# A change to a kernel

A Trainium2 kernel in raw Bass. Each change is traced through the code before it is run; then its result is given, and at the end why.

## The inputs

From the reference program:

~~~python
D_MODEL = 1024
BATCH = 1
SEQ = 256
DEPTH = 1
HEAD_DIM = 64
DIL_GROUPS = ((128, 1), (512, 4), (2048, 16))
DIL_HEADS = 4
DIL_WIDTH = len(DIL_GROUPS) * DIL_HEADS * HEAD_DIM
DIL_OUT = DIL_HEADS * HEAD_DIM
SWA_Q_HEADS = 16
SWA_KV_HEADS = 2
SWA_REP = SWA_Q_HEADS // SWA_KV_HEADS
SWA_WINDOW = 128
SWA_Q_WIDTH = SWA_Q_HEADS * HEAD_DIM
SWA_KV_WIDTH = SWA_KV_HEADS * HEAD_DIM
N_ALIBI_HEADS = SWA_Q_HEADS + len(DIL_GROUPS) * DIL_HEADS
ATTN_BLOCK = 128
SPLIT_SIZES = (DIL_WIDTH, DIL_WIDTH, DIL_WIDTH, SWA_Q_WIDTH, SWA_KV_WIDTH, SWA_KV_WIDTH, D_MODEL, D_MODEL)
SPLIT_POINTS = tuple(sum(SPLIT_SIZES[:i + 1]) for i in range(len(SPLIT_SIZES) - 1))
IN_COLS = sum(SPLIT_SIZES)
N_EXPERTS = 32
TOP_K = 4
D_FF = 1024
SWIGLU_LIMIT = 7.0
SWIGLU_ALPHA = 1.702
MOE_BLOCK = 128
LN_EPS = 1e-5
DEEPNORM_ALPHA = (2 * DEPTH) ** 0.25
DEEPNORM_BETA = (8 * DEPTH) ** -0.25
NEG_INF = -1e30
DEPTH_2 = 2
GRID_W = 64
CTX_LEN = 256
N_MIXERS = 2
CHUNK = 128
A_HEADS = 8
def setup_inputs(seed=0):
    out = dict(first_inputs(seed))
    for name, value in second_inputs(seed + 1).items():
        if name != "x":
            out[name + "_2"] = value
    return out
def setup_inputs(seed=0):
    import zlib
    import numpy as np
    out = dict(_drawn_inputs(seed))
    spreads = {}
    factors = {'sinks': 4.695,
     'b_gate': 6.561,
     'b_up': 8.0,
     'b_down': 4.538,
     'ctx_2': 4.363,
     'c_ctx_2': 5.753,
     'b_mod_2': 4.662,
     'a_norm_g_2': 27.799,
     'a_norm_b_2': 30.034,
     'a_b_s_2': 35.668,
     'b_w_gate_2': 4.322,
     'b_gate_bias_2': 8.0,
     'b_gn_g_2': 64.0}
    for name, (base, spread) in spreads.items():
        noise = np.random.default_rng([zlib.crc32(name.encode()), seed]).standard_normal(out[name].shape)
        drawn = base * np.exp(spread * noise) if base else spread * noise
        out[name] = __import__('jax').numpy.asarray(drawn.astype(out[name].dtype))
    for name, factor in factors.items():
        out[name] = (out[name] * factor).astype(out[name].dtype)
    return out
~~~

## The kernel

This version passes the check below. Parts that the changes do not touch are left out, as marked.

~~~python
from contextlib import ExitStack
import numpy as np
import concourse.bass as bass
from concourse import mybir
F32 = mybir.dt.float32
U32 = mybir.dt.uint32
I32 = mybir.dt.int32
ALU = mybir.AluOpType
ACT = mybir.ActivationFunctionType
AX = mybir.AxisListType
P = 128
D = 1024
KT = D // P
T = 256
TT = T // P
HD = 64
EPS = 1e-5
DIL_HEADS, DIL_GROUPS, SWA_PAIRS = 4, 3, 8
N_SLOPES = 28
SLOPES = [float(np.float32(2.0 ** (-8.0 * (h + 1) / N_SLOPES))) for h in range(N_SLOPES)]
Q_A, K_A, Q_B, K_B, V_T, GATE = 0, 6, 12, 20, 21, 28
V_COLS = 896
N_IN = 11
ALPHA1 = 2.0 ** 0.25
FAR = -1e34
NE, TOPK, SLOTS = 32, 4, 64
PASSES = T // SLOTS
# ... lines 28 to 33 stand in the diff
LOWEST = -3.0e38
SLOT = KT * 512
NSLOT = 6
class Marks:
    def __init__(self, nc, ctx):
        self.nc, self.ctx, self.sems, self.n, self.spare = nc, ctx, {}, {}, []
    def __call__(self, name):
        if name not in self.sems:
            self.sems[name] = self.spare.pop() if self.spare else self.ctx.enter_context(self.nc.semaphore(name))
# ... lines 43 to 47 left out
            def _(sp):
                for name in names:
                    sp.sem_clear(self.sems[name])
# ... lines 51 to 53 left out
    def up(self, ins, name, by=1):
# ... lines 55 to 60 left out
    def __call__(self, ins, name=None):
# ... lines 62 to 64 left out
class Banks:
    def __init__(self, marks):
        self.marks, self.used = marks, [0] * 8
    def plan(self, names, banks):
        table = {}
        for i, name in enumerate(names):
            bank = banks[i % len(banks)]
            table[name] = (bank, self.used[bank])
            self.used[bank] += 1
        return table
    def wait_free(self, pe, where):
        bank, nth = where
        if nth:
            pe.wait_ge(self.marks(f"bank_free{bank}"), nth)
    def fill(self, ins, where):
        ins.then_inc(self.marks(f"bank_full{where[0]}"), 1)
    def wait_full(self, eng, where):
        eng.wait_ge(self.marks(f"bank_full{where[0]}"), where[1] + 1)
    def free(self, ins, where):
        ins.then_inc(self.marks(f"bank_free{where[0]}"), 1)
    def free_chained(self, eng, ins, where):
        ins.then_inc(self.marks(f"bank_free{where[0]}"), 1)
        eng.wait_ge(self.marks(f"bank_free{where[0]}"), where[1] + 1)
class Ring:
    def __init__(self, marks, mem, chunks):
        self.marks, self.mem, self.chunks, self.sent = marks, mem, chunks, 0
        self.at = {}
        for n, (name, _, _) in enumerate(chunks):
            self.at.setdefault(name, n)
    def load(self, sp, end):
        for n in range(self.sent, min(end, len(self.chunks))):
            slot, nth = n % NSLOT, n // NSLOT
            _, src, size = self.chunks[n]
            if nth:
                sp.wait_ge(self.marks(f"chunk_used{slot}"), nth)
            sp.dma_start(self.mem[:, slot, 0:size], src).then_inc(self.marks(f"chunk_in{slot}"), 16)
        self.sent = max(self.sent, min(end, len(self.chunks)))
    def upto(self, name, count):
        return self.at[name] + count + NSLOT
    def wait(self, pe, name, i=0):
        n = self.at[name] + i
        pe.wait_ge(self.marks(f"chunk_in{n % NSLOT}"), 16 * (n // NSLOT + 1))
        return self.mem[:, n % NSLOT, :].rearrange("p (k j) -> p k j", k=KT)
    def used(self, ins, name, i=0):
        ins.then_inc(self.marks(f"chunk_used{(self.at[name] + i) % NSLOT}"), 1)
def products(nc, out, pairs):
    for i, (lhs, rhs) in enumerate(pairs):
        last = nc.tensor.matmul(out, lhs, rhs, start=i == 0, stop=i == len(pairs) - 1)
    return last
class Memory:
    def __init__(self, nc, ctx):
        def sb(name, shape, dtype=F32):
            return ctx.enter_context(nc.sbuf_tensor("sb_" + name, shape, dtype))
        self.ring = sb("ring", [P, NSLOT, SLOT])
        self.arena = sb("arena", [P, 16384])
        self.H = sb("H", [P, 4, D])
        self.X = sb("X", [P, 4, D])
# ... lines 122 to 131 left out
        self.ps = ctx.enter_context(nc.psum_tensor("ps", [P, 8, 512], F32))
    def const(self, name):
        a, n = CONST_AT[name]
        return self.consts[:, a:a + n]
    def part(self, start, *dims):
        size = int(np.prod(dims))
        flat = self.arena[:, start:start + size]
        names = "abcd"[:len(dims)]
        if len(dims) == 1:
            return flat
        return flat.rearrange(f"p ({' '.join(names)}) -> p {' '.join(names)}",
                              **{n: d for n, d in zip(names, dims)})
# ... lines 144 to 165 left out
    for block, (at, nk) in enumerate(((0, 128), (128, 256))):
# ... lines 167 to 172 left out
def attention(nc, d, m, M, banks, ring):
# ... lines 174 to 179 left out
    rows = m.H[:, :, :].rearrange("p a b -> p (a b)")
    xT = rows[:, 0:2048].rearrange("p (k t) -> p k t", k=KT)
    sc = rows[:, 2048:2048 + 2 * 772].rearrange("p (u c) -> p u c", u=2)
    spare = m.X[:, 2:4, :].rearrange("p a b -> p (a b)")
    dist = spare[:, 0:1536].rearrange("p (k c) -> p k c", k=4)
    sinks = spare[:, 1536:1552]
    X = m.X
    ident = m.const("ident")
    units = [("dil", h, b) for b in range(TT) for h in range(DIL_HEADS)]
    units += [("swa", t, b) for b in range(TT) for t in range(SWA_PAIRS)]
    def blocks(unit):
        return (DIL_GROUPS if unit[0] == "dil" else 2), unit[2] + 1
# ... lines 192 to 201 stand in the diff
            ring.load(sp, 2)
# ... lines 203 to 208 stand in the diff
        def _(pe):
            pe.wait_ge(M("xT_in"), 16)
            def channel_tile(chunk, j, out):
                return products(nc, out, [(w[:, k, j * P:(j + 1) * P], xT[:, k, :]) for k in range(KT)])
            w = ring.wait(pe, "w_in", 0)
            for n in range(10):
                if n and n % 2 == 0:
                    w = ring.wait(pe, "w_in", n // 2)
# ... lines 217 to 221 left out
                if n % 2:
                    pe.wait_ge(M(f"bank_full{where[0]}"), where[1] + 1)
                    pe.sem_inc(M(f"chunk_used{(ring.at['w_in'] + n // 2) % NSLOT}"), 1)
            w = ring.wait(pe, "w_in", 5)
# ... lines 226 to 228 left out
            for i in range(4):
                t, piece = i % 2, i // 2
                if i == 2:
                    w = ring.wait(pe, "w_in", 6)
# ... lines 233 to 238 left out
                if t:
                    pe.wait_ge(M(f"bank_full{where[0]}"), where[1] + 1)
                    pe.sem_inc(M(f"chunk_used{(ring.at['w_in'] + 5 + piece) % NSLOT}"), 1)
            for n in range(8):
                if n % 2 == 0:
                    w = ring.wait(pe, "w_in", 7 + n // 2)
# ... lines 245 to 249 left out
                if n % 2:
                    pe.wait_ge(M(f"bank_full{where[0]}"), where[1] + 1)
                    pe.sem_inc(M(f"chunk_used{(ring.at['w_in'] + 7 + n // 2) % NSLOT}"), 1)
            def scores(u):
# ... lines 254 to 258 left out
                for g in range(blocks(units[u])[0]):
                    if kind == "dil":
                        rows_ = slice((h % 2) * HD, (h % 2) * HD + HD)
                        qt, kt = Q_A + 2 * g + h // 2, K_A + 2 * g + h // 2
                    else:
                        rows_ = slice(g * HD, (g + 1) * HD)
                        qt, kt = Q_B + h, K_B
                    at = g * nk if kind == "dil" else g * 512
# ... lines 267 to 275 stand in the diff
                n_seg, nb = blocks(unit)
                turned = m.ps[:, 4:6, :].rearrange("p a b -> p (a b)")
                pe.wait_ge(M("probs_ready"), u + 1)
                if u:
                    pe.wait_ge(M("probsT_ready"), u)
                stride = nb * P + (1 if unit[0] == "swa" else 0)
                for g in range(n_seg):
                    for kb in range(nb):
                        at = g * stride + kb * P
                        i = g * nb + kb
                        last = nc.tensor.transpose(turned[:, i * P:(i + 1) * P], sc[:, u % 2, at:at + P], ident)
# ... lines 287 to 292 stand in the diff
                kind, h, b = unit
                for g in range(n_seg):
                    for kb in range(nb):
                        i = g * nb + kb
                        if kind == "dil":
                            rows_ = slice((h % 2) * HD, (h % 2) * HD + HD)
                            col, start, stop = g * 256 + h * HD, i == 0, i == n_seg * nb - 1
                        else:
                            rows_ = slice(g * HD, (g + 1) * HD)
                            col, start, stop = 768 + g * HD, kb == 0, kb == nb - 1
# ... lines 303 to 305 left out
            wa = ring.wait(pe, "w_proj_a", 0)
            wa = ring.mem[:, ring.at["w_proj_a"] % NSLOT, 0:2048].rearrange("p (k j) -> p k j", k=2)
            pe.wait_ge(M("o_ready"), len(units))
            for i in range(KT):
                if i % 4 == 0:
                    wb = ring.wait(pe, "w_proj_b", i // 4)
# ... lines 312 to 318 left out
                if j == 3:
                    pe.wait_ge(M(f"bank_full{where[0]}"), where[1] + 1)
                    pe.sem_inc(M(f"chunk_used{(ring.at['w_proj_b'] + i // 4) % NSLOT}"), 1)
                    if i == KT - 1:
                        pe.sem_inc(M(f"chunk_used{ring.at['w_proj_a'] % NSLOT}"), 1)
            pe.wait_ge(M("merged_ready"), KT)
            for i in range(4):
                half, t = i // 2, i % 2
                w = ring.wait(pe, "w_out", half)
                where = gx["x", i]
                banks.wait_free(pe, where)
                last = products(nc, m.ps[:, where[0], :], [(gates[:, k, t * P:(t + 1) * P], w[:, k, :]) for k in range(KT)])
                banks.fill(last, where)
                if t:
                    pe.wait_ge(M(f"bank_full{where[0]}"), where[1] + 1)
# ... lines 334 to 339 stand in the diff
                is_q = n < 3 or n >= 6
                ins = nc.scalar.activation(qk[:, 2 * n:2 * n + 2, :].rearrange("p a b -> p (a b)"), m.ps[:, where[0], :],
                                           ACT.Copy, scale=HD ** -0.5 if is_q else 1.0)
                banks.free_chained(act, ins, where)
                act.sem_inc(M("qkv_ready"), 1)
            where = gp["kb", 0]
            banks.wait_full(act, where)
            banks.free_chained(act, nc.scalar.activation(qk[:, K_B, :], m.ps[:, where[0], 0:T], ACT.Copy), where)
            act.sem_inc(M("qkv_ready"), 1)
            for i in range(4):
# ... lines 350 to 354 left out
                act.sem_inc(M("qkv_ready"), 1)
            for n in range(8):
# ... lines 357 to 360 left out
                act.sem_inc(M("gates_ready"), 1)
            def exps(u):
# ... lines 363 to 366 left out
                for s in range(n):
                    part = sc[:, u % 2, s * width:(s + 1) * width]
                    ins = nc.scalar.activation(part, part, ACT.Exp, bias=m.stats[:, 4 + 2 * (u % 2) + s:5 + 2 * (u % 2) + s],
                                               accum_out=m.stats[:, 8 + 2 * (u % 2) + s:9 + 2 * (u % 2) + s])
                ins.then_inc(M("exp_done"), 1)
            def turn(u):
                n_seg, nb = blocks(units[u])
                act.wait_ge(M("probsT_done"), u + 1)
                if u >= 2:
                    banks.wait_full(act, go["o", u - 2])
                n = n_seg * nb * P
# ... lines 378 to 388 stand in the diff
            dve.wait_ge(M("dist_in"), 32)
            def biased(u):
                kind, h, b = units[u]
                nk = P * (b + 1)
# ... lines 393 to 398 left out
                for g in range(n_seg):
                    if kind == "dil":
                        kindd, slope, col, src = 1 + g, SLOPES[16 + 4 * g + h], g * nk, g * nk
                    else:
                        kindd, slope, col, src = 0, SLOPES[8 * g + h], g * (nk + 1), g * 512
                        nc.vector.tensor_copy(sc[:, u % 2, col + nk:col + nk + 1], sinks[:, 8 * g + h:8 * g + h + 1]).then_inc(M("sink_set"), 1)
# ... lines 405 to 426 left out
            def out_of(u):
# ... lines 428 to 430 left out
                if kind == "dil":
                    rows_, tile = slice((h % 2) * HD, (h % 2) * HD + HD), h // 2
                else:
                    rows_, tile = slice(0, P), 2 + h
                ins = nc.vector.tensor_copy(oT[rows_, tile, b * P:(b + 1) * P], m.ps[rows_, where[0], 0:P])
                banks.free_chained(dve, ins, where)
                dve.sem_inc(M("o_ready"), 1)
# ... lines 438 to 447 left out
            for i in range(KT):
                where = gm["m", i]
                banks.wait_full(dve, where)
                ins = nc.vector.tensor_tensor(tmp, m.ps[:, where[0], :].rearrange("p (a b) -> p a b", a=2), both[:, :, i, :], ALU.mult)
# ... lines 452 to 455 left out
            for i in range(4):
# ... lines 457 to 460 left out
                ins = nc.vector.scalar_tensor_tensor(out=part, in0=part, scalar=ALPHA1, in1=m.ps[:, where[0], :], op0=ALU.mult, op1=ALU.add)
# ... lines 462 to 466 left out
def norm_dve(nc, dve, step, m, M, x, n, out=None):
# ... lines 468 to 483 left out
def load_rows(sp, M, m, sources):
    for i, src in enumerate(sources):
        sp.dma_start(row(m, i), src.to_broadcast([P, D])).then_inc(M("rows_in"), 16)
# ... lines 487 to 517 left out
def route(nc, d, m, M, banks, ring):
# ... lines 519 to 521 left out
    turn = banks.plan([("t", i) for i in range(4)], [4, 5, 6, 7])
    small = banks.plan([("logit", t) for t in range(TT)] + [("place", t) for t in range(TT)] + ["total", "gT"], [0, 1, 2, 3])
    with nc.Block() as block:
        @block.sync
        def _(sp):
            load_rows(sp, M, m, [d["lns"][i:i + 1, :] for i in range(4)])
            for dst, src in ((x.router, d["router_w"]), (x.router_b[0:1, :], d["router_b"]), (x.b_gate[0:NE, :], d["b_gate"]),
# ... lines 529 to 534 stand in the diff
            for i in range(4):
                t, half = i // 2, i % 2
                where = turn["t", i]
                banks.wait_free(pe, where)
                pe.wait_ge(M("y_ready"), t + 1)
                for k in range(4):
                    c = (4 * half + k) * P
                    last = nc.tensor.transpose(m.ps[:, where[0], k * P:(k + 1) * P], m.X[:, t, c:c + P], ident)
# ... lines 543 to 545 left out
            for t in range(TT):
                where = small["logit", t]
                banks.wait_free(pe, where)
                pairs = [(x.yT[:, k, t * P:(t + 1) * P], x.router[:, k, :]) for k in range(KT)]
# ... lines 550 to 552 left out
            for t in range(TT):
                where = small["place", t]
                banks.wait_free(pe, where)
                pairs = [(m.const("ones"), x.chosen[:, s, :]) for s in range(t)] + [(m.const("upto"), x.chosen[:, t, :])]
# ... lines 557 to 566 left out
        def _(act):
            for t in range(TT):
                norm_act(nc, act, m, M, n0 + t + 1)
            for i in range(4):
                t, half = i // 2, i % 2
                where = turn["t", i]
                banks.wait_full(act, where)
                ins = nc.scalar.activation(x.yT[:, 4 * half:4 * half + 4, t * P:(t + 1) * P],
                                           m.ps[:, where[0], :].rearrange("p (k c) -> p k c", k=4), ACT.Copy)
                banks.free_chained(act, ins, where)
                act.sem_inc(M("yT_ready"), 1)
            for t in range(TT):
                act.wait_ge(M("top_ready"), t + 1)
                nc.scalar.activation(x.exp[:, 0:TOPK], x.exp[:, 0:TOPK], ACT.Exp).then_inc(M("top_exp"), 1)
        @block.vector
        def _(dve):
            step = Chain(M, dve, "dve_step")
            dve.wait_ge(M("rows_in"), m.rows_sent)
            for t in range(TT):
                X = m.X[:, t, :]
# ... lines 587 to 590 left out
            for t in range(TT):
# ... lines 592 to 613 left out
                dve.sem_inc(M("gates_known"), 1)
            step(nc.vector.memset(x.place, -1.0))
            for t in range(TT):
                where = small["place", t]
                banks.wait_full(dve, where)
                ins = nc.vector.tensor_tensor(x.place[:, t, 0:NE], m.ps[:, where[0], 0:NE], x.chosen[:, t, :], ALU.mult)
# ... lines 620 to 629 left out
def moe(nc, d, m, M, banks, ring):
# ... lines 631 to 642 left out
    def at(p, e, base=0):
# ... lines 644 to 655 left out
    with nc.Block() as block:
        @block.sync
        def _(sp):
            with sp.Fori(1, NE) as e:
                for c in range(PER_EXPERT):
                    sp.wait_ge(M(used_base[c]), e + nth[c])
                    sp.dma_start(m.ring[:, slot[c], :], d["moe"][bass.ds(e, 1), c, :, :].rearrange("e p j -> (e p) j"))\
                        .then_inc(M(load_base[c]), 16)
            ring.sent = ch0 + PER_EXPERT * NE
            def body(p):
                if p == 1:
                    for c in range(PER_EXPERT):
                        sp.wait_ge(M(used_base[c]), NE + nth[c])
                with sp.Fori(0, NE) as e:
                    for c in range(PER_EXPERT):
                        sp.wait_ge(M(f"more_used{c}"), e + ((p - 1) * NE + 1))
                        sp.dma_start(m.ring[:, slot[c], :], d["moe"][bass.ds(e, 1), c, :, :].rearrange("e p j -> (e p) j"))\
                            .then_inc(M(f"more_in{c}"), 16)
                if p == PASSES - 1:
                    for c in range(PER_EXPERT):
                        sp.wait_ge(M(f"more_used{c}"), (PASSES - 1) * NE + 1)
            overflow(sp, body)
            ring.load(sp, ch0 + PER_EXPERT * NE + NSLOT)
        @block.tensor
        def _(pe):
# ... lines 681 to 692 left out
            def scatter():
                for n in range(2):
                    rows = slice(n * SLOTS, (n + 1) * SLOTS)
# ... lines 696 to 706 left out
            def one_pass(p):
                arrived = lambda c, e: pe.wait_ge(M(load_base[c] if p == 0 else f"more_in{c}"),
                                                  16 * (e + nth[c] + 1) if p == 0 else 16 * (at(p, e) + 1))
                used = lambda ins, c: ins.then_inc(M(used_base[c] if p == 0 else f"more_used{c}"), 1)
# ... lines 711 to 733 left out
                        last = nc.tensor.transpose(m.ps[:, 6, j * P:(j + 1) * P], x.h[:, j * P:(j + 1) * P], m.const("ident"))
# ... lines 735 to 739 left out
                        last = nc.tensor.matmul(m.ps[:, 4, t * P:(t + 1) * P], x.weigh[:, t, :], m.const("ident"), start=True, stop=True)
# ... lines 741 to 755 left out
        def _(act):
            def xe_out(p, count):
                act.wait_ge(M(name("gather_done", p)), count)
                nc.scalar.activation(x.xe.rearrange("p a b -> p (a b)"), m.ps[:, 7, :], ACT.Copy).then_inc(M(name("xe_ready", p)), 1)
            def one_pass(p):
                primed(act, p, "weighT_ready", "ye_ready")
                xe_out(p, picked(p, 0, 1))
                with act.Fori(0, NE) as e:
# ... lines 764 to 767 left out
                    nc.scalar.activation(x.hT.rearrange("p a b c -> p (a b c)"), m.ps[:, 6, :], ACT.Copy).then_inc(M(name("hT_ready", p)), 1)
                    act.wait_ge(M(name("added", p)), at(p, e, 2))
                    act.wait_ge(M(name("weigh_turned", p)), at(p, e, 2))
                    nc.scalar.activation(x.weighT, m.ps[:, 4, 0:T], ACT.Copy).then_inc(M(name("weighT_ready", p)), 1)
                    act.wait_ge(M(used_base[5] if p == 0 else "more_used5"), e + nth[5] + 1 if p == 0 else at(p, e, 2))
                    nc.scalar.activation(x.ye, m.ps[:, 6, :], ACT.Copy).then_inc(M(name("ye_ready", p)), 1)
# ... lines 774 to 778 left out
        def _(dve):
# ... lines 780 to 788 left out
                nc.vector.tensor_copy(x.select[0:NE, :], m.const("ident")[0:NE, bass.ds(e, 1)].to_broadcast([NE, SLOTS]))\
# ... lines 790 to 828 left out
            for t in range(TT):
                X = m.X[:, t, :]
                step(nc.vector.scalar_tensor_tensor(out=X, in0=X, scalar=ALPHA1,
                                                    in1=m.ps[:, 2 * t:2 * t + 2, :].rearrange("p a b -> p (a b)"), op0=ALU.mult, op1=ALU.add))
# ... lines 833 to 888 stand in the diff
    hT = m.part(0, KT, tiles * P)
    plan = banks.plan([(t, n) for t in range(tiles) for n in range(2)], list(range(8)))
    base = M.n.get("h_ready_now", 0)
    with nc.Block() as block:
        @block.sync
        def _(sp):
            load_rows(sp, M, m, [mod_row(d, layer, s, w) for s in range(tiles // 2) for w in (scale, shift)])
            if (layer, scale) == (1, SCALE1):
                ring.load(sp, ring.at["b_w_in"] + NSLOT)
        @block.vector
        def _(dve):
            step = Chain(M, dve, "dve_step")
            dve.wait_ge(M("rows_in"), m.rows_sent)
            for t in range(tiles):
                step(nc.vector.tensor_tensor(m.H[:, t, :], m.X[:, t, :], row(m, 2 * (t // 2)), ALU.mult))
                step(nc.vector.tensor_tensor(m.H[:, t, :], m.H[:, t, :], row(m, 2 * (t // 2) + 1), ALU.add), "h_ready_now")
        @block.tensor
        def _(pe):
            for t in range(tiles):
                pe.wait_ge(M("h_ready_now"), base + t + 1)
                for n in range(2):
                    where = plan[t, n]
                    banks.wait_free(pe, where)
                    for k in range(4):
                        last = nc.tensor.transpose(m.ps[:, where[0], k * P:(k + 1) * P],
                                                   m.H[:, t, (4 * n + k) * P:(4 * n + k + 1) * P], m.const("ident"))
                    banks.fill(last, where)
        @block.scalar
        def _(act):
            for t in range(tiles):
                for n in range(2):
                    where = plan[t, n]
                    banks.wait_full(act, where)
                    ins = nc.scalar.activation(hT[:, 4 * n:4 * n + 4, t * P:(t + 1) * P],
                                               m.ps[:, where[0], :].rearrange("p (k c) -> p k c", k=4), ACT.Copy)
                    banks.free(ins, where)
def residual(nc, d, m, M, banks, sums, layer, gate, which, tiles, out=None):
# ... lines 926 to 929 left out
    with nc.Block() as block:
        @block.sync
        def _(sp):
            load_rows(sp, M, m, [mod_row(d, layer, 0, gate), mod_row(d, layer, tiles // 2 - 1, gate),
                                 d["ln_g"][2 * layer + which:2 * layer + which + 1, :], d["ln_b"][2 * layer + which:2 * layer + which + 1, :]])
            if out is not None:
                view = out.rearrange("a (t p) c -> p (a t) c", p=P)
                for t in range(tiles):
                    sp.wait_ge(M("x_done"), base + t + 1)
                    sp.dma_start(view[:, t, :], m.X[:, t, :]).then_inc(M("stored"), 16)
                sp.wait_ge(M("stored"), 16 * tiles)
        @block.scalar
        def _(act):
            for t in range(tiles):
                norm_act(nc, act, m, M, n0 + t + 1)
        @block.vector
        def _(dve):
            step = Chain(M, dve, "dve_step")
            dve.wait_ge(M("rows_in"), m.rows_sent)
            for t in range(tiles):
                X = m.X[:, t, :]
                for n in range(2):
                    where = sums[t, n]
                    banks.wait_full(dve, where)
                    half = slice(n * 512, (n + 1) * 512)
                    ins = nc.vector.tensor_tensor(tmp[:, half], m.ps[:, where[0], :], row(m, t // 2)[:, half], ALU.mult)
                    banks.free_chained(dve, ins, where)
                step(nc.vector.scalar_tensor_tensor(out=X, in0=X, scalar=ALPHA2, in1=tmp, op0=ALU.mult, op1=ALU.add))
                norm_dve(nc, dve, step, m, M, X, n0 + t + 1)
                step(nc.vector.tensor_tensor(X, X, row(m, 2), ALU.mult))
                step(nc.vector.tensor_tensor(X, X, row(m, 3), ALU.add), "x_done")
def chunk_mlp(nc, d, m, M, banks, ring):
# ... lines 962 to 974 left out
    with nc.Block() as block:
        @block.sync
        def _(sp):
            sp.dma_start(w_s, d["a_w_s"]).then_inc(M("mlp_in"), 16)
            sp.dma_start(b_s, d["a_b_s"]).then_inc(M("mlp_in"), 16)
            load_rows(sp, M, m, [d["a_norm"][i:i + 1, :] for i in range(2)])
            ring.load(sp, ring.at["w_q0"] + 2 + NSLOT - FREE_SLOTS)
# ... lines 982 to 1010 left out
                        last = nc.tensor.transpose(m.ps[:, where[0], k * P:(k + 1) * P], u[:, t, c:c + P], m.const("ident"))
# ... lines 1012 to 1047 left out
        def _(dve):
# ... lines 1049 to 1057 left out
            for t in range(tiles):
                dve.wait_ge(M("z_ready"), 3 * tiles + t + 1)
                for n in range(2):
# ... lines 1061 to 1063 left out
                    bias = b_s[:, 4 * n:4 * n + 4].rearrange("p (h c) -> p h c", c=1).to_broadcast([P, 4, P])
                    ins = nc.vector.tensor_tensor(tmp[:, half].rearrange("p (h c) -> p h c", h=4),
# ... lines 1066 to 1074 left out
def scores(nc, d, m, M, banks, ring, layer, tiles):
# ... lines 1076 to 1081 left out
    groups = [(t, p, i) for t in range(tiles) for i in range(2) for p in range(2)]
    sc = banks.plan(groups, [4, 5, 6, 7])
    L = f"_{layer}"
    with nc.Block() as block:
        @block.sync
        def _(sp):
            sp.dma_start(keys, d["keys"][layer]).then_inc(M("keys_in"), 16)
            ring.load(sp, ring.at[f"w_q{layer}"] + 2 + NSLOT - FREE_SLOTS)
        @block.tensor
        def _(pe):
# ... lines 1092 to 1103 left out
            for t, p, i in groups:
# ... lines 1105 to 1108 left out
                rows_ = slice(p * HD, (p + 1) * HD)
# ... lines 1110 to 1114 left out
        def _(act):
            for h in range(PH):
                where = q["q", h]
                banks.wait_full(act, where)
                banks.free_chained(act, nc.scalar.activation(qT[:, h, :], m.ps[:, where[0], 0:tok], ACT.Copy), where)
                act.sem_inc(M("qT_ready" + L), 1)
            by_pair = out[:, 0:tiles * PAIRS * SCORES].rearrange("p (i a k) -> p i a k", a=2, k=SCORES // 2)
            for t, p, i in groups:
                where = sc[t, p, i]
                banks.wait_full(act, where)
                pair = t * PAIRS + 2 * i
                banks.free(nc.scalar.activation(by_pair[:, pair:pair + 2, p, :], m.ps[:, where[0], :].rearrange("p (i k) -> p i k", i=2),
                                                ACT.Copy), where)
        @block.vector
        def _(dve):
            at = tiles * PAIRS * SCORES
            dve.wait_ge(M("qT_ready" + L), PH)
            nc.vector.memset(out[:, at:at + SCORES], 0.0).then_inc(M("list_ended"), 1)
            dve.wait_ge(M("list_ended"), layer + 1)
class Search:
    def __init__(self, nc, dve, m, M, total):
        self.nc, self.dve, self.m, self.M, self.n, self.total = nc, dve, m, M, 0, total
        at = (4 * PAIRS + 1) * SCORES
        def part(size):
            nonlocal at
            at += size
            return pair_scores(m)[:, at - size:at]
# ... lines 1142 to 1156 left out
        for ins in instructions:
# ... lines 1158 to 1160 left out
    def stage(self, n, scores_at, exp_count):
# ... lines 1162 to 1198 left out
        elif n in (14, 15):
            half, rows_ = n - 14, 2 * PK
# ... lines 1201 to 1226 left out
def peer(nc, d, m, M, banks, layer, tiles, first):
# ... lines 1228 to 1231 left out
    pairs = PH // 2
    slots = PH * PK
    with nc.Block() as block:
        @block.gpsimd
        def _(pool):
            for t in range(tiles):
                with pool.Fori(0, pairs) as i:
                    for hh in range(2):
                        done = i * 2 * PK + ((first + t) * slots + hh * PK)
                        pool.wait_ge(M("idx_ready"), i * 2 + ((first + t) * PH + layer + hh + 1))
                        for lot in range(PK // LOT):
                            for table, bufs, free, arrived in ((d[f"u{layer}"], u_buf, "u_free", "u_in"),
                                                               (d[f"v{layer}"], v_buf, "v_free", "v_in")):
                                for j in range(LOT):
                                    k = lot * LOT + j
                                    b = k % BUFS
                                    pool.wait_ge(M(free), done + k + 1)
                                    pool.sem_inc(M("gather_ticket"), 1)
                                    pool.indirect_dma_start(bufs[b], None, table, bass.IndirectOffsetOnAxis(cur[hh][:, k:k + 1], 0))\
                                        .then_inc(M(f"{arrived}{b}"), 16)
        @block.vector
        def _(dve):
# ... lines 1254 to 1264 left out
            for t in range(tiles):
                with dve.Fori(0, pairs) as i:
                    done = searched + t * PAIRS + 1
                    following = Search(nc, dve, m, M, lambda n: i * SEARCH_STEPS + (done * SEARCH_STEPS + n))
                    def stage(n):
# ... lines 1270 to 1338 left out
def gla(nc, d, m, M, banks, ring):
# ... lines 1340 to 1348 left out
    H = m.H[:, :, :].rearrange("p a b -> p (a b)")
# ... lines 1350 to 1385 left out
    with nc.Block() as block:
        @block.sync
        def _(sp):
            sp.dma_start(w_gl, d["b_w_gl"]).then_inc(M("gla_in"), 16)
            sp.dma_start(w_gate[0:RANK + 1, :, :], d["b_w_gate"]).then_inc(M("gla_in"), 16)
            sp.dma_start(gn, d["b_gn_g"].to_broadcast([P, D])).then_inc(M("gla_in"), 16)
            ring.load(sp, ring.at["b_w_out"] + 2 + NSLOT)
        @block.tensor
        def _(pe):
# ... lines 1395 to 1399 left out
            for n, job in enumerate(jobs):
# ... lines 1401 to 1404 left out
                if kind in ("kT", "qT"):
                    for half in range(2):
                        col = (2 * i + half) * P
# ... lines 1408 to 1439 left out
                    banks.fill(nc.tensor.matmul(m.ps[:, where[0], :], m.const(("after", "before")[j]), g[:, t, j, :], start=True, stop=True), where)
            where = sufs["decay"]
            banks.wait_free(pe, where)
            for t in range(tiles):
                for j in range(2):
                    for h in range(GH):
                        col = (j * GH + h) * 8 + 2 * t
# ... lines 1447 to 1461 left out
            for h in range(GH):
# ... lines 1463 to 1472 left out
                for s in range(8):
                    for j in range(2):
                        t, c = steps[j][s]
                        rows_ = slice(c * CH, (c + 1) * CH)
# ... lines 1477 to 1497 left out
                        last = nc.tensor.transpose(m.ps[:, where[0], c * P:(c + 1) * P], o[:, t, at:at + P], m.const("ident"))
# ... lines 1499 to 1579 left out
        def _(dve):
# ... lines 1581 to 1583 left out
            for n, (t, j) in enumerate([(t, j) for t in range(tiles) for j in range(2)]):
# ... lines 1585 to 1589 left out
                ins = nc.vector.scalar_tensor_tensor(out=a, in0=z, scalar=-1.0, in1=low, op0=ALU.mult, op1=ALU.max)
                banks.free_chained(dve, ins, where)
                dve.sem_inc(M("abs_ready"), 1)
# ... lines 1593 to 1604 left out
            def masked(h):
# ... lines 1606 to 1611 left out
                for j in range(2):
                    part = a[:, j * T:(j + 1) * T].rearrange("p (t i) -> p t i", t=TT)
                    mask = m.const(("fwd", "bwd")[j]).rearrange("p (o i) -> p o i", o=1).to_broadcast([P, TT, P])
                    ins = nc.vector.tensor_tensor(part, part, mask, ALU.mult)
# ... lines 1616 to 1620 left out
            for h in range(GH):
                if h + 1 < GH:
                    masked(h + 1)
                for s in range(7):
                    for j in range(2):
# ... lines 1626 to 1635 left out
                        else:
                            col = (j * GH + h) * 8 + 2 * t + c
                            ins = nc.vector.scalar_tensor_tensor(out=new, in0=S[:, j, (s - 1) % 2, :], scalar=decay[:, col:col + 1], in1=kv_,
                                                                 op0=ALU.mult, op1=ALU.add)
                        banks.free_chained(dve, ins, there)
                        dve.sem_inc(M(f"state_ready{j}"), 1)
# ... lines 1642 to 1652 left out
LASTING = ("bank_", "chunk_", "dve_step", "rows_in", "variance_ready", "std_ready", "consts_in")
def program(nc, d, out):
    with ExitStack() as ctx:
        m = Memory(nc, ctx)
        d = dict(d, mod=nc.dram_tensor("mod_rows", [2, 2, 6 * D], F32, kind="Internal").ap())
# ... lines 1658 to 1669 stand in the diff
        chunks += [("b_w_in", d["b_w_in"][n], SLOT) for n in range(6)]
        chunks += [("b_w_out", d["b_w_out"][n], SLOT) for n in range(2)]
        chunks += [("w_q1", d["w_q"][1, n], SLOT) for n in range(2)]
        ring = Ring(M, m.ring, chunks)
        attention(nc, d, m, M, banks, ring)
# ... lines 1675 to 1681 stand in the diff
        modulate(nc, d, m, M, banks, ring, 0, SCALE2, SHIFT2, 4)
        scores(nc, d, m, M, banks, ring, 0, 4)
        sums = peer(nc, d, m, M, banks, 0, 4, 0)
        residual(nc, d, m, M, banks, sums, 0, GATE2, 1, 4)
        modulate(nc, d, m, M, banks, ring, 1, SCALE1, SHIFT1, 4)
        sums = gla(nc, d, m, M, banks, ring)
        residual(nc, d, m, M, banks, sums, 1, GATE1, 0, 2)
        modulate(nc, d, m, M, banks, ring, 1, SCALE2, SHIFT2, 2)
# ... lines 1690 to 1692 left out
def chunked(w):
    lead = w.shape[:-2]
    n = w.shape[-1] // 512
    w = w.reshape(*lead, KT, P, n, 512)
    k = len(lead)
    return np.ascontiguousarray(w.transpose(*range(k), k + 2, k + 1, k, k + 3)).reshape(*lead, n, P, KT * 512)
# ... lines 1699 to 1702 left out
def layout(i):
# ... lines 1704 to 1708 left out
    out = {
# ... lines 1710 to 1714 left out
        "w_out": chunked(i["w_out"][0]),
# ... lines 1716 to 1718 left out
        "router_w": i["router_w"][0].reshape(KT, P, NE).transpose(1, 0, 2),
        "router_b": i["router_b"],
        "b_gate": i["b_gate"][0],
        "b_up": i["b_up"][0],
# ... lines 1723 to 1730 stand in the diff
        "a_norm": np.stack([i["a_norm_g_2"][0], i["a_norm_b_2"][0]]),
        "a_w_s": i["a_w_s_2"][0].transpose(2, 0, 1),
        "a_b_s": i["a_b_s_2"][0].T,
        "a_w_out": chunked(i["a_w_out_2"][0]),
        "b_w_in": chunked(np.concatenate([i["b_w_in_2"][0][:, a:b] for a, b in ((512, 1024), (1024, 2048), (0, 512), (2048, 3072))], 1)),
        "b_w_gl": i["b_w_in_2"][0][:, 3072:].reshape(KT, P, 2 * RANK).transpose(1, 0, 2),
# ... lines 1737 to 1761 left out
~~~

## The check

Each version is built for the chip and then run in the instruction-level simulator with its race detector on. The run must end, and the outputs must be finite and agree with the reference within bounds. A version can fail by a data race, a semaphore race, a deadlock, NaN or inf, wrong values, a read of memory that it has not written, or a refusal by the build. The simulator fills memory that was never written with NaN and refuses most reads of bytes that still belong to an earlier tile. The race detector takes semaphore waits and drains, with what follows from them, as order. Queue order serves between TensorE's matmuls and transposes, except in the row-tile case below; on another engine it does not order a compute instruction's write after an earlier compute instruction's read, whatever the distance. It also counts as data races, when nothing orders them, two engines on one PSUM bank and 32-partition quadrant, reads included; two matmuls from different row tiles of one tiling mode into one bank and quadrant; and two Pool instructions in which different Q7 cores both read or both write the same 16 partitions, the cores being counted from each operand's start partition. A wait on an engine's compute instruction covers its earlier compute instructions. Most reads of SBUF or PSUM bytes last written under another tensor's name are refused, padding included.

## Change 1, to the kernel above

~~~diff
--- before.py
+++ after.py
@@ -28,6 +28,7 @@
 PER_EXPERT = 6
 LIMIT, SW_ALPHA = 7.0, 1.702
 ALPHA2 = 4.0 ** 0.25
+SHIFT1, SCALE1, GATE1, SHIFT2, SCALE2, GATE2 = range(6)
 PH, PK, NKEY = 8, 16, 128
 GH, DK, DV, RANK, TAU = 4, 128, 256, 16, 16.0
 CH = 64
@@ -192,10 +193,27 @@
     proj = [("qk", n) for n in range(10)] + [("kb", 0)] + [("v", i) for i in range(4)]
     proj += [("gate", n) for n in range(8)]
     gp = banks.plan(proj, [0, 1, 2, 3])
-    go = banks.plan([("o", u) for u in range(len(units))], [6, 7])
+    go = banks.plan([("o", u) for u in range(len(units))], [6])
+    c = rows[:, 3592:3608].rearrange("p (k s) -> p k s", k=KT)
+    silu_c = rows[:, 3608:3624].rearrange("p (k s) -> p k s", k=KT)
+    bias = m.part(15872, 512)
+    stage = rows[:, 0:1024].rearrange("p (a b) -> p a b", a=2)
+    n_mod = 2 * 6 * D // (4 * 512)
+    assert len(units) == 4 * n_mod
+    mods = banks.plan([("mod", i) for i in range(n_mod)], [7])
     gm = banks.plan([("m", i) for i in range(KT)], [0, 1, 2, 3])
     gx = banks.plan([("x", i) for i in range(4)], [4, 5, 6, 7])
     with nc.Block() as block:
+        @block.gpsimd
+        def _(pool):
+            for i in range(n_mod):
+                pool.wait_ge(M("mod_staged"), i + 1)
+                for g in range(4):
+                    col = (4 * (i % (n_mod // 2)) + g) * 512
+                    pool.dma_start(d["mod"][i // (n_mod // 2), :, col:col + 512], stage[32 * g:32 * g + 2, i % 2, :])\
+                        .then_inc(M(f"mod_out{i % 2}"), 16)
+            for i in range(2):
+                pool.wait_ge(M(f"mod_out{i}"), 64 * (n_mod // 2))
         @block.sync
         def _(sp):
             sp.dma_start(xT, d["xT"]).then_inc(M("xT_in"), 16)
@@ -203,6 +221,8 @@
             sp.dma_start(m.consts[:, :], d["consts"]).then_inc(M("consts_in"), 16)
             sp.dma_start(dist, d["dist"]).then_inc(M("dist_in"), 16)
             sp.dma_start(sinks, d["sinks"].to_broadcast([P, 16])).then_inc(M("dist_in"), 16)
+            sp.dma_start(c, d["c"]).then_inc(M("c_in"), 16)
+            sp.dma_start(bias[0:4 * n_mod, :], d["b_mod"]).then_inc(M("c_in"), 16)
             sp.dma_start(X[:, 0:TT, :], d["x"].rearrange("(t p) c -> p t c", p=P)).then_inc(M("x_in"), 16)
             ring.load(sp, ring.upto("w_out", 2))
         @block.tensor
@@ -267,9 +287,26 @@
                     last = nc.tensor.matmul(out[:, at:at + nk], qk[rows_, qt, b * P:(b + 1) * P],
                                             qk[rows_, kt, 0:nk], start=True, stop=True)
                 last.then_inc(M("scores_done"), 1)
+            def modulation(u):
+                i, quarter = u // 4, u % 4
+                where = mods["mod", i]
+                w = ring.wait(pe, "w_mod", u).rearrange("p k j -> p (k j)").rearrange("p (k j) -> p k j", k=2)
+                if quarter == 0:
+                    banks.wait_free(pe, where)
+                    for g in range(4):
+                        nc.tensor.matmul(m.ps[32 * g:32 * g + 2, where[0], :], ident[0:4 * n_mod, 4 * i + g:4 * i + g + 1].to_broadcast([4 * n_mod, 2]),
+                                         bias[0:4 * n_mod, :], start=True, stop=False, skip_group_check=True)
+                for k in range(2):
+                    for g in range(4):
+                        last = nc.tensor.matmul(m.ps[32 * g:32 * g + 2, where[0], :], silu_c[:, 2 * quarter + k, :],
+                                                w[:, k, g * 512:(g + 1) * 512], start=False, stop=quarter == 3 and k == 1,
+                                                skip_group_check=True)
+                ring.used(last, "w_mod", u)
             pe.wait_ge(M("qkv_ready"), 15)
             pe.wait_ge(M("consts_in"), 16)
             pe.wait_ge(M("gates_ready"), 8)
+            pe.wait_ge(M("c_in"), 32)
+            pe.wait_ge(M("silu_ready"), 1)
             scores(0)
             scores(1)
             for u, unit in enumerate(units):
@@ -287,6 +324,7 @@
                 last.then_inc(M("probsT_done"), 1)
                 if u + 2 < len(units):
                     scores(u + 2)
+                modulation(u)
                 pe.wait_ge(M("probsT_ready"), u + 1)
                 where = go["o", u]
                 banks.wait_free(pe, where)
@@ -334,6 +372,8 @@
                     pe.sem_inc(M(f"chunk_used{(ring.at['w_out'] + half) % NSLOT}"), 1)
         @block.scalar
         def _(act):
+            act.wait_ge(M("c_in"), 32)
+            nc.scalar.activation(silu_c, c, ACT.Silu).then_inc(M("silu_ready"), 1)
             for n in range(10):
                 where = gp["qk", n]
                 banks.wait_full(act, where)
@@ -378,11 +418,28 @@
                 nc.scalar.activation(pT[:, u % 2, :, :].rearrange("p a b -> p (a b)")[:, 0:n],
                                      m.ps[:, 4:6, :].rearrange("p a b -> p (a b)")[:, 0:n], ACT.Copy)\
                     .then_inc(M("probsT_ready"), 1)
+            def mod_out(i):
+                n = ring.at["w_mod"] + 4 * i + 3
+                act.wait_ge(M(f"chunk_used{n % NSLOT}"), n // NSLOT + 1)
+                if i >= 2:
+                    act.wait_ge(M(f"mod_out{i % 2}"), 64 * (i // 2))
+                where = mods["mod", i]
+                for g in range(4):
+                    which = (4 * (i % (n_mod // 2)) + g) // 2
+                    rows_ = slice(32 * g, 32 * g + 2)
+                    last = nc.scalar.activation(stage[rows_, i % 2, :], m.ps[rows_, where[0], :], ACT.Copy,
+                                                bias=1.0 if which in (SCALE1, SCALE2) else 0.0)
+                banks.free(last, where)
+                act.wait_ge(M(f"bank_free{where[0]}"), where[1] + 1)
+                act.sem_inc(M("mod_staged"), 1)
             exps(0)
             for u in range(len(units)):
                 if u + 1 < len(units):
                     exps(u + 1)
                 turn(u)
+                if u % 4 == 0 and u:
+                    mod_out(u // 4 - 1)
+            mod_out(n_mod - 1)
         @block.vector
         def _(dve):
             step = Chain(M, dve, "dve_step")
@@ -529,6 +586,8 @@
                              (x.b_up[0:NE, :], d["b_up"]), (x.b_down[0:NE, :], d["b_down"])):
                 sp.dma_start(dst, src).then_inc(M("router_in"), 16)
             ring.load(sp, ring.at["moe"] + NSLOT)
+            sp.dma_start(m.X[:, 2:4, :], d["ctx"].rearrange("(t p) c -> p t c", p=P)).then_inc(M("ctx_in"), 16)
+            sp.wait_ge(M("ctx_in"), 16)
         @block.tensor
         def _(pe):
             ident = m.const("ident")
@@ -833,56 +892,6 @@
                 norm_dve(nc, dve, step, m, M, X, n0 + t + 1)
                 step(nc.vector.tensor_tensor(X, X, row(m, 2), ALU.mult))
                 step(nc.vector.tensor_tensor(X, X, row(m, 3), ALU.add))
-SHIFT1, SCALE1, GATE1, SHIFT2, SCALE2, GATE2 = range(6)
-def modulations(nc, d, m, M, banks, ring):
-    bias = m.part(0, 2, 6 * D)
-    c = m.H[:, 0, 0:KT * 2].rearrange("p (k s) -> p k s", k=KT)
-    sc = m.H[:, 0, 16:16 + KT * 2].rearrange("p (k s) -> p k s", k=KT)
-    stage = m.H[0:2, 1:4, :].rearrange("p a (b c) -> p (a b) c", b=2)
-    n_stage = 6
-    groups = [(layer, n) for layer in range(2) for n in range(12)]
-    plan = banks.plan(groups, [0, 1, 2, 3])
-    with nc.Block() as block:
-        @block.sync
-        def _(sp):
-            sp.dma_start(c, d["c"]).then_inc(M("c_in"), 16)
-            sp.dma_start(bias[0:1, :, :], d["b_mod"].rearrange("(o l) n -> o l n", o=1)).then_inc(M("c_in"), 16)
-            sp.dma_start(m.X[:, 2:4, :], d["ctx"].rearrange("(t p) c -> p t c", p=P)).then_inc(M("ctx_in"), 16)
-            for layer in range(2):
-                for n in range(12):
-                    i = 12 * layer + n
-                    ring.load(sp, ring.at["w_mod0"] + i + NSLOT)
-                    sp.wait_ge(M("mod_staged"), i + 1)
-                    sp.dma_start(d["mod"][layer, :, n * 512:(n + 1) * 512], stage[:, i % n_stage, :]).then_inc(M(f"mod_out{i % n_stage}"), 16)
-            for i in range(n_stage):
-                sp.wait_ge(M(f"mod_out{i}"), 16 * (len(groups) // n_stage))
-            sp.wait_ge(M("ctx_in"), 16)
-        @block.tensor
-        def _(pe):
-            pe.wait_ge(M("c_in"), 32)
-            pe.wait_ge(M("silu_c"), 1)
-            for layer, n in groups:
-                w = ring.wait(pe, "w_mod0", 12 * layer + n)
-                where = plan[layer, n]
-                banks.wait_free(pe, where)
-                pairs = [(m.const("ones")[0:1, 0:2], bias[0:1, layer, n * 512:(n + 1) * 512])]
-                pairs += [(sc[:, k, :], w[:, k, :]) for k in range(KT)]
-                banks.fill(products(nc, m.ps[0:2, where[0], :], pairs), where)
-                pe.wait_ge(M(f"bank_full{where[0]}"), where[1] + 1)
-                pe.sem_inc(M(f"chunk_used{(ring.at['w_mod0'] + 12 * layer + n) % NSLOT}"), 1)
-        @block.scalar
-        def _(act):
-            act.wait_ge(M("c_in"), 32)
-            nc.scalar.activation(sc, c, ACT.Silu).then_inc(M("silu_c"), 1)
-            for i, (layer, n) in enumerate(groups):
-                where = plan[layer, n]
-                banks.wait_full(act, where)
-                if i >= n_stage:
-                    act.wait_ge(M(f"mod_out{i % n_stage}"), 16 * (i // n_stage))
-                ins = nc.scalar.activation(stage[:, i % n_stage, :], m.ps[0:2, where[0], :], ACT.Copy,
-                                           bias=1.0 if n // 2 in (SCALE1, SCALE2) else 0.0)
-                banks.free_chained(act, ins, where)
-                act.sem_inc(M("mod_staged"), 1)
 def mod_row(d, layer, stream, which):
     return d["mod"][layer, stream:stream + 1, which * D:(which + 1) * D]
 def modulate(nc, d, m, M, banks, ring, layer, scale, shift, tiles):
@@ -1658,12 +1667,11 @@
         M = Marks(nc, ctx)
         banks = Banks(M)
         chunks = [("w_in", d["w_in"][n], SLOT) for n in range(N_IN)]
+        chunks += [("w_mod", d["w_mod"][n], SLOT) for n in range(24)]
         chunks += [("w_proj_a", d["w_proj_a"], 2 * D)]
         chunks += [("w_proj_b", d["w_proj_b"][n], SLOT) for n in range(2)]
         chunks += [("w_out", d["w_out"][n], SLOT) for n in range(2)]
         chunks += [("moe", d["moe"][n // PER_EXPERT, n % PER_EXPERT], SLOT) for n in range(PER_EXPERT * NE)]
-        for layer in range(2):
-            chunks += [(f"w_mod{layer}", d["w_mod"][layer, n], SLOT) for n in range(12)]
         chunks += [("a_w_in", d["a_w_in"][n], SLOT) for n in range(4)]
         chunks += [("a_w_out", d["a_w_out"][n], SLOT) for n in range(2)]
         chunks += [("w_q0", d["w_q"][0, n], SLOT) for n in range(2)]
@@ -1675,7 +1683,6 @@
         route(nc,d,m,M,banks,ring)
         moe(nc,d,m,M,banks,ring)
         M.retire(LASTING)
-        modulations(nc, d, m, M, banks, ring)
         modulate(nc, d, m, M, banks, ring, 0, SCALE1, SHIFT1, 4)
         sums = chunk_mlp(nc, d, m, M, banks, ring)
         residual(nc, d, m, M, banks, sums, 0, GATE1, 0, 4)
@@ -1723,8 +1730,8 @@
         "b_down": i["b_down"][0],
         "c": np.stack([i["c_2"][0], i["c_ctx_2"]]).reshape(2, KT, P).transpose(2, 1, 0),
         "ctx": i["ctx_2"][0],
-        "w_mod": chunked(i["w_mod_2"]),
-        "b_mod": i["b_mod_2"],
+        "w_mod": i["w_mod_2"].reshape(2, 4, 2, P, 3, 2048).transpose(0, 4, 1, 3, 2, 5).reshape(24, P, SLOT),
+        "b_mod": i["b_mod_2"].reshape(24, 512),
         "ln_g": i["ln_g_2"].reshape(4, D),
         "ln_b": i["ln_b_2"].reshape(4, D),
         "a_w_in": chunked(np.concatenate([i["a_w_in_2"][0][:, D:], i["a_w_in_2"][0][:, :D]], 1)),
~~~

### Trace

1. The diff, hunk by hunk.
   - Mode indices: `SHIFT1..GATE2` move to the top of the file.
   - Attention setup: `go` shrinks from banks [6, 7] to [6]. New views are `c`, `silu_c` and `stage` in `m.H`, and `bias` in the arena at 15872. A new plan `mods` takes bank 7.
   - Pool: a new block stores `stage` to `d["mod"]`, using `mod_staged`, `mod_out0` and `mod_out1`.
   - Sync: two new loads on `c_in`.
   - Tensor: `modulation(u)` writes bank 7 and releases `w_mod` chunks. It is called once per unit.
   - Scalar: a Silu into `silu_c`, and `mod_out(i)`, which reads bank 7 and writes `stage`.
   - Route: `ctx` is loaded into `m.X[:, 2:4, :]` on `ctx_in`.
   - The block `modulations` is removed, with its loads, waits and call.
   - Chunk list: 24 `w_mod` chunks move ahead of `w_proj_a`.
   - Host layout: `w_mod` and `b_mod` are reshaped.

2. Sizes. `n_mod` = 2·6·1024/2048 = 6, and the units number 2·4 + 2·8 = 24 = 4·6, so the assert holds. `sc` ends at 2048 + 1544 = 3592, `c` takes 3592:3608 and `silu_c` takes 3608:3624, inside 4096. `bias` ends at 16384, the arena's width. The other arena parts of attention are in lines 174 to 179, left out.

3. Does the new weight layout match its use? Chunk u is layer·12 + third·4 + quarter, with `[P, 2, 2048]` inside. `modulation(u)` has i = u//4 = 3·layer + third. It pairs `silu_c[:, 2*quarter+k, :]` with contraction rows quarter·256 + k·128 + p. For u = 17, i = 4 and quarter = 1: layer 1, third 1, columns 2048 + 512g. The store uses layer 4//3 = 1 and col (4·1+g)·512, the same columns. Bias row 4i+g = 16+g is layer 1, piece 4+g of 12. The values line up.

4. Do the bias matmuls and the accumulation hold in PSUM? Each g writes partitions 32g:32g+2, a separate quadrant. The Trainium skill (PSUM) says that a starting matmul clears a bank over the quadrants it writes, so the four starts do not clear one another. Later matmuls with `start=False` reach the same columns and add. The bias matmul contracts 24 rows and the others 128, which are not two row tiles of one tiling mode. Starts at 0, 32, 64 and 96 are legal column tiles.

5. Do ring slots keep their counts? `w_in` is 0..10, `w_mod` 11..34, `w_proj_a` 35, `w_proj_b` 36 and 37, `w_out` 38 and 39, `moe` from 40. `moe` was at 16 before, and 16 mod 6 = 40 mod 6 = 4, so its slots are unchanged. `a_w_in` was at 16+192+24 = 232 and is now at 40+192 = 232. Chunk 11 in slot 5 waits for `chunk_used5` ≥ 1, from `w_in` 5. Chunk 34 in slot 4 waits for 5, which chunk 28 supplies. The sync load end is 38+2+6 = 46, through the first six `moe` chunks.

6. Does `mod_out` read bank 7 only when complete? For i = 0, n = 11+3 = 14, slot 2, wait 3. Chunks 2, 8 and 14 give 1, 2 and 3, so this waits for quarter 3's last matmul. For i = 5, n = 34, slot 4, wait 6: chunks 4, 10, 16, 22, 28 and 34 give six. A wait on that matmul covers the earlier ones, so the read is ordered.

7. Can PE and ACT block one another inside the loop? `modulation(4)` calls `banks.wait_free` with where (7, 1), so it needs `bank_free7` ≥ 1. ACT supplies it in `mod_out(0)`, after `turn(4)`. `turn(4)` needs `probsT_done` 5, which PE increments before `modulation(4)`. The scores of unit 5 were issued at u = 3. The loop goes round. At the end, `mod_out(5)` follows `turn(23)` and needs only `modulation(23)`. `bank_free7` ends at 6.

8. Are `stage` and its stores ordered? `stage` overlays `xT`, last read by the projections. ACT has taken the projection banks of its own loops, through their full marks, before `mod_out(0)`. Pool waits for `mod_staged`, which ACT increments after waiting for its own last copy. For i = 2, ACT waits for `mod_out0` ≥ 64, four DMAs of 16. The final 64·3 = 192 on each semaphore matches three rounds.

9. Does single-bank `go` hold? Output u has where (6, u). PE waits for `bank_free6` ≥ u, given by `free_chained` in `out_of(u-1)`. ACT's `wait_full` on `go["o", u-2]` asks for u-1 fills of bank 6. `go` ends with 24 planned uses of bank 6; its fills are in lines 303 to 305, left out, and those lines are unchanged.

10. What remains of bank 7 after the loop? `plan` counts uses through `self.used[bank] += 1`, so `mods` raises `used[7]` from 0 to 6. Then `gx` over [4, 5, 6, 7] gives `gx["x", 3]` = (7, 6). The free side is in step: `wait_free` asks for 6 and `mod_out` gave 6.

11. Is the full side in step too? `wait_full` asks for `bank_full7` ≥ 6 + 1 = 7. The marks come from `fill`: `ins.then_inc(self.marks(f"bank_full{where[0]}"), 1)`. In `modulation` the only increment is `ring.used(last, "w_mod", u)`, which raises `chunk_used`. `mod_out` waits for `chunk_used` and then frees. Neither raises `bank_full7`. Before the change, `go` put twelve outputs in bank 7 with fills; now none land there. `gp` and `gm` stay on banks 0 to 3. So `bank_full7` is 0 when the output projection begins.

12. Followed to the end: at i = 3, half = 1 and t = 1. PE passes `wait_free`, runs the products, and `banks.fill(last, where)` makes `bank_full7` = 1. Then `if t:` runs `pe.wait_ge(M(f"bank_full{where[0]}"), where[1] + 1)`, that is ≥ 7. No later instruction raises it, for PE itself stands there. The wait for `chunk_used` of the second `w_out` chunk also stays unmet, so sync stops at its reload of that slot, and the Block cannot close.

13. Route's load of `ctx` comes in a later Block, which is not reached. Whether `moe` uses `m.X[:, 2:4, :]` is in left-out lines and cannot matter first.

14. Weighed: the addresses, layout, accumulation, staging and ring counts of the new path close on printed lines. The bank 7 count does not: six uses are planned and freed but never marked full, so PE waits for 7 with the semaphore at 1 on every schedule. The forecast is a hang in the attention block, at its last output product.

Verdict before the run: it deadlocks (chance of passing: 3 in 100).

### Result

The version deadlocked.

~~~text
DeadlockException: Deadlock detected!
simulate(): machine quiescent with 6 timeline(s) still parked — deadlock:
  Core 0: PE waits for an instruction of its own.
  The program has branches, so an instruction said to be still to come may never run.
  Core 0: PE is stuck at I-1291 (EventSemaphore, just after kernel.py:113): bank_full7 (Sem143) is 1 and must be >= 7. PE I-2150 (Matmult, kernel.py:601) would add 1, but comes 24 instructions after this wait, on the same engine; 38 more instructions would add to it.
  Core 0: PL is stuck at I-2109 (EventSemaphore): barrier_Pool_Activation_PE_DVE_SP_gather (Sem96) is 1 and must be >= 4. SP I-2106 (Drain, just before kernel.py:543) would add 1, but comes 2 instructions after I-178, where SP is stuck; 70 more instructions would add to it.
  Core 0: DVE is stuck at I-2093 (TensorScalarPtr, kernel.py:518): bank_full7 (Sem143) is 1 and must be >= 7. PE I-2150 (Matmult, kernel.py:601) would add 1, but comes 24 instructions after I-1291, where PE is stuck; 38 more instructions would add to it.
  Core 0: ACT is stuck at I-2101 (EventSemaphore, just before kernel.py:538): barrier_Pool_Activation_PE_DVE_SP_release (Sem97) is 0 and must be >= 1. PL I-2110 (EventSemaphore) would add 4, but comes 1 instruction after I-2109, where PL is stuck; 17 more instructions would add to it.
  Core 0: SP is stuck at I-178 (DMACopy, kernel.py:101): chunk_used3 (Sem117) is 6 and must be >= 7. PE I-1291 (EventSemaphore, just after kernel.py:113) would add 1, but PE is stuck at it; 4 more instructions would add to it.
~~~

## Trying a fix

Steps 11 and 12 found it. PE's wait at I-1291 and DVE's at I-2093 both want `bank_full7` ≥ 7; it is 1, the output product's own fill. The six modulation groups must supply the other six. SP's `chunk_used3` at 6 of 7 follows from PE's stop.

~~~diff
--- before.py
+++ after.py
@@ -302,5 +302,10 @@
                                                 w[:, k, g * 512:(g + 1) * 512], start=False, stop=quarter == 3 and k == 1,
                                                 skip_group_check=True)
-                ring.used(last, "w_mod", u)
+                if quarter == 3:
+                    banks.fill(last, where)
+                    pe.wait_ge(M(f"bank_full{where[0]}"), where[1] + 1)
+                    pe.sem_inc(M(f"chunk_used{(ring.at['w_mod'] + u) % NSLOT}"), 1)
+                else:
+                    ring.used(last, "w_mod", u)
             pe.wait_ge(M("qkv_ready"), 15)
             pe.wait_ge(M("consts_in"), 16)
@@ -420,6 +425,5 @@
                     .then_inc(M("probsT_ready"), 1)
             def mod_out(i):
-                n = ring.at["w_mod"] + 4 * i + 3
-                act.wait_ge(M(f"chunk_used{n % NSLOT}"), n // NSLOT + 1)
+                banks.wait_full(act, mods["mod", i])
                 if i >= 2:
                     act.wait_ge(M(f"mod_out{i % 2}"), 64 * (i // 2))
~~~

Each group's last matmul now fills bank 7, so six marks precede the output product's seventh. PE waits only for its own matmul before raising `chunk_used`, the pattern used elsewhere, so ring counts stay and no cycle appears. Each next fill follows `bank_free7`, so ACT's wait cannot race. What remains is the code after attention, not yet run: the early `ctx` load into `m.X[:, 2:4, :]` could meet a use in left-out lines. Chance of passing: 86 in 100.

The patched version passed the check.

The pass confirms that six fills close bank 7's count; the patched version was not run on a chip. The first hunk cures the fault. It makes PE wait for its own matmul at the end of each modulation group before issuing more. The second hunk, which moves `mod_out` onto the full mark, adds no increment, and no run tested it alone. The forecast's possible clash over `ctx`, a guess at left-out lines, did not appear.

## Why change 1 failed

The rule comes from the code: `plan` counts a use of a bank, and that use must be both filled and freed, because the next user's two waits are worked out from the one count. Before the change bank 7 carried outputs of `go`, likely filled in the left-out lines 303 to 305 and freed in `out_of`, so both sides kept step. A chip would hang as well, since the Trainium skill's page on debugging hangs names unsatisfiable semaphore waits as a cause; not run there.

The trace in hindsight. The trace's verdict was right. Step 11 decided it, with "So `bank_full7` is 0 when the output projection begins", and step 12 followed it to the hang. Step 12 also foresaw SP's reload: the second `w_out` chunk is 39, in slot 3, where SP stands. Step 7's "needs only `modulation(23)`" leaves out that `mod_out(5)` also waits for `mod_out1` at 128, from Pool's stores of groups 1 and 3; those stores wait only for `mod_staged`, which ACT raises for groups 0 to 3 before it comes to `mod_out(5)`, so its conclusion stands. The deadlocked run already showed that PE and ACT go round the unit loop, step 7's question. Steps 2, 9 and 13 left the arena's other parts, the bank 6 fills and `moe`'s use of X to left-out lines; the patched version passes with those lines as they were. Step 14's "close on printed lines" is therefore too strong for the place of `bias` in the arena.

To carry over. When a change gives a bank to a new plan whose uses are counted, check that each planned use which another use of that bank follows raises both the full and the free semaphore, then recompute the next user's waits on that bank.
